# Hybrid delta-rule and gated-recurrence token block with a feed-forward layer

A Trainium2 kernel in Tile, and a series of changes to it. Each change is traced through the code, then its result is given.

The kernel projects 256 tokens head by head: weights arrive by DMA into "w" tiles, `split` turns them into a rounded part and a remainder, and the tensor engine accumulates their products in PSUM. For the first eight heads gdn_mix builds decayed key products in PA, gdn_invert inverts their 16-wide diagonal blocks on GpSimd, and the generator gdn_solve extends the inverse to Y and applies it to V. Calls of `step` advance gdn_solve between projection matmuls, so that its small products interleave with the heads that follow. The mixed heads go to yTa and yTb for the output projection, and a feed-forward layer uses plain products and seven-product sum schemes. Dependencies recorded per tile, and the slots of each tag, order the engines.

## The inputs

The reference program's inputs, by name, type and shape:

~~~text
x: float32 [1, 256, 2048]
w_in: float32 [1, 2048, 8208]
conv_w: float32 [1, 4, 3072]
gdn_a_log: float32 [1, 8]
gdn_dt_bias: float32 [1, 8]
gdn_norm_w: float32 [1, 128]
hgrn_lb_logits: float32 [2, 1024]
hgrn_norm_w: float32 [1, 128]
w_out: float32 [1, 2048, 2048]
norm_mix_w: float32 [1, 2048]
norm_ffn_w: float32 [1, 2048]
w_ff1: float32 [1, 2048, 8192]
w_ff2: float32 [1, 8192, 2048]
norm_final_w: float32 [2048]
~~~

## The kernel

This version passes the check below. Parts that the changes do not touch are left out, as marked.

~~~python
from contextlib import ExitStack
import concourse.bass as bass
import concourse.tile as tile
from concourse import mybir
from concourse._compat import with_exitstack
F32 = mybir.dt.float32
F32R = mybir.dt.float32r
AF = mybir.ActivationFunctionType
ALU = mybir.AluOpType
AX = mybir.AxisListType
PSUM = bass.MemoryType.PSUM
DRAM = bass.MemoryType.DRAM
P = 128
T = 256
D = 2048
KT = D // P
DFF = 8192
NH = 8
CH = 64
EPS = 1e-6
NKEEP = 130
LEVELS = (32, 16, 8, 4, 2)
NL = len(LEVELS)
NM = NL + 1
_CONST_COLS = {}
def _constants():
# ... lines 27 to 36 left out
    for n, m in enumerate(LEVELS[1:] + (1,)):
        hm[:, n if m > 1 else NM - 1] = (a // (2 * m) == b // (2 * m)) & (a % (2 * m) < m) & (b % (2 * m) >= m)
    hm[:, NM - 2] = a == b
    parts = {
# ... lines 41 to 43 left out
        "ones": np.ones((P, P)),
        "upper": same & (i <= j),
        "m0": m0,
        "m1": m1,
# ... lines 48 to 56 left out
    for name, v in parts.items():
        _CONST_COLS[name] = (at, at + v.shape[1])
        at += v.shape[1]
        cols.append(np.asarray(v, np.float32))
    return np.ascontiguousarray(np.concatenate(cols, 1))
RB, UB, MXB = 2, 1, 2
SOLVE_AT, INVERT_AT = 3, 7
@with_exitstack
def hybrid_block(ctx: ExitStack, tc: tile.TileContext, x, xt, w_in, w_ab, params, w_out, w_ff1, w_ff2,
                 norm_final_w, consts, out):
    nc = tc.nc
    PE, ACT, DVE, POOL, SP = nc.tensor, nc.scalar, nc.vector, nc.gpsimd, nc.sync
    def view(ap, off, dims):
        return bass.AP(ap.tensor, ap.offset + off, [list(ap.ap[0])] + [list(d) for d in dims])
    nc.scalar.preload_act_table_set("natural_log_exp_and_others")
    cpool = ctx.enter_context(tc.tile_pool(name="cpool", bufs=1))
    wpool = ctx.enter_context(tc.tile_pool(name="wpool", bufs=4))
    spool = ctx.enter_context(tc.tile_pool(name="spool", bufs=3))
    bpool = ctx.enter_context(tc.tile_pool(name="bpool", bufs=1))
    dpool = ctx.enter_context(tc.tile_pool(name="dpool", bufs=1, space=DRAM))
    yctx = ExitStack()
    hpool = yctx.enter_context(tc.tile_pool(name="hpool", bufs=1))
    ypool = yctx.enter_context(tc.tile_pool(name="ypool", bufs=1))
    NYA = 12
    yTa = ypool.tile([P, NYA, 2 * T], F32R, tag="yT", name="yTa")
    mctx = ExitStack()
    mp = mctx.enter_context(tc.tile_pool(name="mp", bufs=1))
    psP = mctx.enter_context(tc.tile_pool(name="psP", bufs=2, space=PSUM))
    psM = mctx.enter_context(tc.tile_pool(name="psM", bufs=MXB, space=PSUM))
    def wtile():
        return wpool.tile([P, 2048], F32, tag="w", name="w")
    def acc_p(tag):
        return psP.tile([P, 512], F32, tag=tag, name="acc")
    def mx(name):
        return psM.tile([P, 512], F32, tag="mx", name=name)
    def sv(name):
        return psM.tile([P, 512], F32, tag="sv", name=name, bufs=4 - MXB)
    last_lo = [None]
    def split(w, n, hi=None, lo=None, pieces=1, eng=DVE):
        if hi is None:
            hi = spool.tile([P, n], F32R, tag="hi", name="hi")
            lo = spool.tile([P, n], F32R, tag="lo", name="lo")
        if pieces == 1:
            ACT.copy(hi, w)
            last_lo[0] = eng.tensor_tensor(out=lo, in0=w, in1=hi.bitcast(F32), op=ALU.subtract)
        else:
            for i in range(pieces):
                s = slice(i * n // pieces, (i + 1) * n // pieces)
                split(w[:, s], None, hi[:, s], lo[:, s], eng=eng)
        return hi, lo
    big = hpool.tile([P, 2 * D], F32, tag="h", name="big")
    x3 = big.rearrange("p (k t) -> p k t", k=KT)
    cst = cpool.tile([P, NKEEP], F32, tag="cst", name="cst")
    cst_a = mp.tile([P, consts.shape[1] - NKEEP], F32, tag="cst", name="cst_a")
    prm = cpool.tile([P, NPARAM], F32, tag="prm", name="prm")
    w_first = [wtile() for _ in range(2)]
    ACT.dma_start(prm, params)
    def load(eng, dst, src, pieces):
        for a, b in pieces:
            eng.append((dst[:, a:b], src[:, a:b]))
# ... lines 117 to 123 left out
    wab = mp.tile([P, KT, 16], F32, tag="Xt", name="wab")
    def C(name):
        a, b = _CONST_COLS[name]
        return cst[:, a:b] if b <= NKEEP else cst_a[:, a - NKEEP:b - NKEEP]
# ... lines 128 to 131 left out
    xT = bpool.tile([P, KT, 2 * T], F32R, tag="xT", name="xT")
    rB = cpool.tile([P, T], F32, tag="rB", name="rB")
    junk = mp.tile([P, 1024], F32, tag="big", name="junk")
    sums = mp.tile([P, 1024], F32, tag="u", name="sums")
    def to_T(dst, k, pt, wcol):
        ACT.activation(dst[:, k, 0:T], pt, AF.Copy, scale=wcol)
        DVE.scalar_tensor_tensor(out=dst[:, k, T:2 * T], in0=pt, scalar=wcol,
                                 in1=dst[:, k, 0:T].bitcast(F32), op0=ALU.mult, op1=ALU.subtract)
# ... lines 140 to 145 left out
    ones_r = cpool.tile([P, P], F32R, tag="ones_r", name="ones_r")
    def squares(c, after):
        t = junk if c else sums
        DVE.tensor_copy(t[:, 0:1], after)
        ACT.activation(t, big[:, c * 1024:(c + 1) * 1024], AF.Square)
        if c:
            DVE.tensor_tensor(out=sums, in0=sums, in1=junk, op=ALU.add)
        if c == 3:
            DVE.tensor_copy(ones_r[:, 0:1], after)
            DVE.tensor_copy(ones_r, ones)
    gnw = cpool.tile([P, 4], F32, tag="gnw", name="gnw")
    rcol = gnw[:, 2:4]
    def row_scales():
        for n in (512, 256):
            DVE.tensor_tensor(out=sums[:, 0:n], in0=sums[:, 0:n], in1=sums[:, n:2 * n], op=ALU.add)
        prb = mx("prb")
        PE.matmul(prb[:, 0:T], lhsT=ones, rhs=sums[:, 0:T], start=True, stop=True)
        for hf in range(2):
            PE.matmul(prb[:, T + hf:T + hf + 1], lhsT=sums[:, hf * P:(hf + 1) * P], rhs=ones[:, 0:1],
                      start=True, stop=True)
        ACT.activation(rB, prb[:, 0:T], AF.Ln, bias=eps, scale=1.0 / D)
        ACT.activation(rB, rB, AF.Exp, scale=-0.5)
        ACT.activation(rcol, prb[:, T:T + 2], AF.Ln, bias=eps, scale=1.0 / D)
        ACT.activation(rcol, rcol, AF.Exp, scale=-0.5)
    par = cpool.tile([P, 6, NH], F32, tag="par", name="par")
    lb, oml = par[:, 0, :], par[:, 1, :]
    def sigmoid_parts(u, r, n):
        ACT.activation(u, r, AF.Abs)
        ACT.activation(u, u, AF.Exp, scale=-1.0)
        ACT.activation(u, u, AF.Ln, bias=1.0)
    def parameters():
        l0, l1 = cols[:, 34:42], cols[:, 42:50]
        DVE.tensor_tensor(out=par[:, 2, :], in0=l0, in1=l1, op=ALU.max)
        DVE.tensor_tensor(out=par[:, 3, :], in0=l0, in1=par[:, 2, :], op=ALU.subtract)
        DVE.tensor_tensor(out=par[:, 4, :], in0=l1, in1=par[:, 2, :], op=ALU.subtract)
        ACT.activation(par[:, 3:5, :], par[:, 3:5, :], AF.Exp)
        DVE.tensor_tensor(out=par[:, 5, :], in0=par[:, 3, :], in1=par[:, 4, :], op=ALU.add)
        DVE.reciprocal(par[:, 5, :], par[:, 5, :])
        DVE.tensor_tensor(out=lb, in0=par[:, 3, :], in1=par[:, 5, :], op=ALU.mult)
        DVE.tensor_scalar(oml, lb, -1.0, 1.0, ALU.mult, ALU.add)
        DVE.tensor_scalar(gnw[:, 0:1], cols[:, 32:33], float(P) ** -0.5, None, ALU.mult)
        DVE.tensor_copy(gnw[:, 1:2], cols[:, 33:34])
    gate = cpool.tile([P, 2, 16], F32, tag="gate", name="gate")
    nsc = cpool.tile([P, 6, NH], F32, tag="nsc", name="nsc")
    def gates():
        ab = spool.tile([P, KT, 2, 16], F32R, tag="hi", name="ab")
        split(wab, None, ab[:, :, 0, :], ab[:, :, 1, :])
        pab = mx("pab")
        for k in range(KT):
            PE.matmul(pab[0:32, :], lhsT=ab[:, k].rearrange("p s c -> p (s c)"), rhs=xT[:, k, :],
                      start=(k == 0), stop=(k == KT - 1))
        abt = mp.tile([32, 2 * T], F32, tag="uz", name="abt")
        DVE.tensor_tensor(out=abt.rearrange("p (a t) -> p a t", a=2), in0=pab[0:32, :].rearrange("p (a t) -> p a t", a=2),
                          in1=rB[0:32, :].unsqueeze(1).to_broadcast([32, 2, T]), op=ALU.mult)
        pg = mx("pg")
        for hf in range(2):
            for part in range(2):
                c = part * T + hf * P
                PE.matmul(pg[:, hf * 16:(hf + 1) * 16], lhsT=abt[:, c:c + P], rhs=C("sel")[0:32, :],
                          start=(part == 0), stop=(part == 1))
        raw = mp.tile([P, 2, 16], F32, tag="raw", name="raw")
        u = mp.tile([P, 2, 16], F32, tag="gu", name="gu")
        pgv = pg[:, 0:32].rearrange("p (f c) -> p f c", f=2)
        DVE.tensor_tensor(out=raw[:, :, 0:NH], in0=pgv[:, :, 0:NH],
                          in1=hp[:, 1, :].unsqueeze(1).to_broadcast([P, 2, NH]), op=ALU.add)
        DVE.tensor_copy(raw[:, :, NH:], pgv[:, :, NH:])
        sigmoid_parts(u, raw, 32)
        ea = mp.tile([P, NH], F32, tag="ea", name="ea")
        ACT.activation(ea, hp[:, 0, :], AF.Exp)
        sp = mp.tile([P, 2, NH], F32, tag="sp", name="sp")
        DVE.scalar_tensor_tensor(out=sp, in0=raw[:, :, 0:NH], scalar=0.0, in1=u[:, :, 0:NH], op0=ALU.max, op1=ALU.add)
        DVE.scalar_tensor_tensor(out=gate[:, :, 0:NH], in0=sp, scalar=-1.0,
                                 in1=ea.unsqueeze(1).to_broadcast([P, 2, NH]), op0=ALU.mult, op1=ALU.mult)
        DVE.scalar_tensor_tensor(out=u[:, :, NH:], in0=raw[:, :, NH:], scalar=0.0, in1=u[:, :, NH:],
                                 op0=ALU.min, op1=ALU.subtract)
        ACT.activation(gate[:, :, NH:], u[:, :, NH:], AF.Exp)
        pn = mx("pn")
        g0, g1 = gate[:, 0, 0:NH], gate[:, 1, 0:NH]
        def red(n, *terms):
            for i, (m, g) in enumerate(terms):
                PE.matmul(pn[:, n * NH:(n + 1) * NH], lhsT=m, rhs=g, start=(i == 0), stop=(i == len(terms) - 1))
        red(0, (C("m0"), g0))
        red(1, (C("m1"), g0))
        red(2, (C("m2"), g0))
        red(3, (C("m2"), g0), (ones[0:CH], gate[0:CH, 1, 0:NH]))
        red(4, (C("m0"), g1))
        red(5, (C("m1"), g1))
        DVE.tensor_copy(nsc.rearrange("p a h -> p (a h)"), pn[:, 0:48])
        pr = mx("pgr")
        for hf in range(2):
            PE.matmul(pr[0:NH, hf * P:(hf + 1) * P], lhsT=gate[:, hf, 0:NH], rhs=C("upper"), start=True, stop=True)
        gr = mp.tile([NH, T], F32, tag="A", name="gr")
        ACT.copy(gr, pr[0:NH, 0:T])
        POOL.dma_start(scr_g, gr)
    tiles = [0]
    held_back = []
    between = []
    def step(ins):
        for it in between[:1]:
            with tc.issue_after(ins.ins) if ins is not None else ExitStack():
                if next(it, True):
                    between.remove(it)
    def w_next():
# ... lines 249 to 253 left out
        if n == 2:
            for c in range(4):
                SP.dma_start(w[:, c * 512:(c + 1) * 512], w_in[n][:, c * 512:(c + 1) * 512])
        else:
            SP.dma_start(w, w_in[n])
        if n == 3:
# ... lines 260 to 263 left out
    def halves_of(w, n):
        for q in range(2):
            hi, lo = split(w[:, q * 1024:(q + 1) * 1024], 1024, pieces=2 if n < 3 else 1)
            if n in (2, 3):
                squares(2 * (n - 2) + q, lo[:, 0:1].bitcast(F32))
            yield q, hi, lo
    def project(dsts, eng, bank):
        ng = len(dsts)
        accs = [bank() for _ in range(ng)]
        for kh in range(ng):
            w, n = w_next()
            for q, hi, lo in halves_of(w, n):
                hi = hi.rearrange("p (k g c) -> p k g c", g=ng, c=P)
                lo = lo.rearrange("p (k g c) -> p k g c", g=ng, c=P)
                for kk in range(8 // ng):
                    k = (2 * kh + q) * (8 // ng) + kk
                    for g in range(ng):
                        PE.matmul(accs[g], lhsT=hi[:, kk, g, :], rhs=xT[:, k, :], start=(k == 0), stop=False)
                        mm = PE.matmul(accs[g][:, T:], lhsT=lo[:, kk, g, :], rhs=xT[:, k, 0:T],
                                       start=False, stop=(k == KT - 1))
                    step(mm)
        for g in range(ng):
            lot = mp.tile([P, T], F32, tag="lot", name="lot", bufs=2)
            ACT.copy(lot, accs[g][:, T:])
            if n < 3:
                DVE.tensor_tensor(out=dsts[g], in0=accs[g][:, 0:T], in1=lot, op=ALU.add)
                held_back.append(dsts[g])
            else:
                DVE.tensor_tensor(out=lot, in0=accs[g][:, 0:T], in1=lot, op=ALU.add)
                eng.tensor_tensor(out=dsts[g], in0=lot, in1=rB, op=ALU.mult)
    tok = [None]
    def project_tokens(c):
        if c == 0:
            tok[0] = [acc_p("tok") for _ in range(2)]
        accs = tok[0]
        w, n = w_next()
        for q, hi, lo in halves_of(w, n):
            for kk in range(2):
                k = c * 4 + q * 2 + kk
                cs = slice(kk * 512, (kk + 1) * 512)
                for hf in range(2):
                    for a, ww in ((0, hi), (T, hi), (0, lo)):
                        mm = PE.matmul(accs[hf], lhsT=xT[:, k, a + hf * P:a + hf * P + P], rhs=ww[:, cs],
                                       start=(k == 0 and a == 0 and ww is hi), stop=(k == KT - 1 and ww is lo))
                    step(mm)
        if n == 3:
            row_scales()
            for dst in held_back:
                POOL.tensor_tensor(out=dst, in0=dst, in1=rB, op=ALU.mult)
    def tokens_out(dst):
        for hf in range(2):
            ACT.activation(dst[:, hf, :], tok[0][hf], AF.Copy, scale=rcol[:, hf:hf + 1])
    def silu(Z):
        u = mp.tile([P, 512], F32, tag="uz", name="uz")
        if len(Z.shape) == 3:
            u = u.rearrange("p (a c) -> p a c", a=2)
        sigmoid_parts(u, Z, 512)
        DVE.scalar_tensor_tensor(out=u, in0=Z, scalar=0.0, in1=u, op0=ALU.min, op1=ALU.subtract)
        ACT.activation(u, u, AF.Exp)
        DVE.tensor_tensor(out=Z, in0=Z, in1=u, op=ALU.mult)
    PA0 = big[:, 0:5 * 768].rearrange("p (n a t) -> p n a t", n=5, a=2)
    PA1 = mp.tile([P, 3, 2, 384], F32, tag="PA1", name="PA1")
    def PA(hd):
        return PA0[:, hd] if hd < 5 else PA1[:, hd - 5]
    V = mp.tile([P, NH, 2, P], F32, tag="V", name="V")
    SZ = mp.tile([P, 2, 2, 512], F32, tag="SZ", name="SZ")
    scr_g = dpool.tile([NH, T], F32, tag="scr_g", name="scr_g")
    scr_a = dpool.tile([NH, 2, 4, 32, 32], F32, tag="scr_a", name="scr_a")
    HB = 16
    scr_x = dpool.tile([NH * 8, 2, HB * HB], F32, tag="scr_x", name="scr_x")
    def gdn_project(hd):
        pre = mp.tile([P, 4, T], F32, tag="gx", name="pre").rearrange("p a t -> p (a t)")[:, 0:3 * (T + 3)]
        pre = pre.rearrange("p (a t) -> p a t", a=3)
        POOL.memset(pre[:, :, 0:3], 0.0)
        project((pre[:, 0, 3:], pre[:, 1, 3:]), POOL, lambda: acc_p("acc"))
        project((pre[:, 2, 3:],), POOL, lambda: sv("accv"))
        project_tokens(hd % 4)
        if hd % 4 == 3:
            tokens_out(SZ[:, hd // 4])
            for hf in range(2):
                silu(SZ[:, hd // 4, hf])
        return pre
    def gdn_mix(hd, pre):
        R = mp.tile([P, 3, T], F32, tag="R", name="R", bufs=RB)
        for i in range(3):
            def wc(j):
                n = j * 24 + i * 8 + hd
                return cw[:, n:n + 1]
# ... lines 352 to 355 left out
        u = mp.tile([P, 3, T], F32, tag="u", name="u", bufs=UB)
        sigmoid_parts(u, R, 3 * T)
        DVE.scalar_tensor_tensor(out=u, in0=R, scalar=0.0, in1=u, op0=ALU.min, op1=ALU.subtract)
        ACT.activation(u, u, AF.Exp)
        DVE.tensor_tensor(out=R, in0=R, in1=u, op=ALU.mult)
# ... lines 361 to 364 left out
        shi = mp.tile([P, 2 * T], F32R, tag="Xn", name="shi")
        slo = mp.tile([P, 2 * T], F32R, tag="Yd", name="slo")
        ACT.activation(shi, R[:, 0:2, :].rearrange("p a t -> p (a t)"), AF.Square)
        DVE.tensor_tensor(out=u[:, 0:2, :], in0=R[:, 0:2, :], in1=R[:, 0:2, :], op=ALU.mult)
        POOL.tensor_tensor(out=slo, in0=u[:, 0:2, :].rearrange("p a t -> p (a t)"), in1=shi.bitcast(F32), op=ALU.subtract)
        pss = mx("pss")
        PE.matmul(pss, lhsT=ones_r, rhs=shi, start=True, stop=False)
        PE.matmul(pss, lhsT=ones_r, rhs=slo, start=False, stop=True)
        ri = u[:, 0:2, :].rearrange("p a t -> p (a t)")
        ACT.activation(ri, pss, AF.Ln, bias=eps)
        ACT.activation(ri, ri, AF.Exp, scale=-0.5)
        qk = R[:, 0:2, :]
        DVE.tensor_tensor(out=qk, in0=qk, in1=u[:, 0:2, :], op=ALU.mult)
        big2 = mp.tile([P, 1024], F32, tag="big", name="dt")
        dt, pg = big2[:, 0:384], big2[:, 512:512 + T]
        POOL.dma_start(pg, scr_g[hd:hd + 1, :].to_broadcast([P, T]))
        DVE.tensor_tensor(out=dt[:, 0:T].rearrange("p (a t) -> p a t", t=CH),
                          in0=pg[:, 0:T].rearrange("p (a t) -> p a t", t=CH),
                          in1=nsc[:, 0:4, hd:hd + 1].to_broadcast([P, 4, CH]), op=ALU.add)
        DVE.tensor_tensor(out=dt[:, T:384].rearrange("p (a t) -> p a t", t=CH),
                          in0=pg[:, P:T].rearrange("p (a t) -> p a t", t=CH),
                          in1=nsc[:, 4:6, hd:hd + 1].to_broadcast([P, 2, CH]), op=ALU.add)
        dd = view(dt, 0, [[256, 2], [1, P]])
        DVE.tensor_tensor(out=dd, in0=dd, in1=C("causal").unsqueeze(1).to_broadcast([P, 2, P]), op=ALU.add)
        ACT.activation(dt, dt, AF.Exp)
        pk0, pk1 = mx("pk0"), mx("pk1")
        PE.matmul(pk0, lhsT=R[:, 1, 0:P], rhs=qk.rearrange("p a t -> p (a t)"), start=True, stop=True)
        PE.matmul(pk1[:, 0:T], lhsT=R[:, 1, P:T], rhs=R[:, 0:2, P:T], start=True, stop=True)
        for s, pk, n in ((0, pk0, T), (1, pk1, P)):
            o0 = s * T
            DVE.scalar_tensor_tensor(out=PA(hd)[:, :, o0:o0 + n],
                                     in0=pk[:, 0:2 * n].rearrange("p (a t) -> p a t", a=2),
                                     scalar=gate[:, s, NH + hd:NH + hd + 1],
                                     in1=dt[:, o0:o0 + n].unsqueeze(1).to_broadcast([P, 2, n]),
                                     op0=ALU.mult, op1=ALU.mult)
        for b in range(4):
            POOL.dma_start(scr_a[hd, :, b].rearrange("t s c -> s t c"),
                          view(PA(hd)[32 * b:32 * b + 32, 1, :], 32 * b, [[256, 2], [1, 32]]))
    yTb = {}
    def yT(k, a, b):
        return yTa[:, k, a:b] if k < NYA else yTb[0][:, k - NYA, a:b]
    def finish_heads(h0, nh, po, sz, group, scale, bank):
        if h0 >= NYA and not yTb:
            yTb[0] = ypool.tile([P, 2 * NH - NYA, 2 * T], F32R, tag="yb", name="yTb")
        ss = mp.tile([P, 2, nh], F32, tag=f"ss{nh}", name="ss")
        sq = mp.tile([P, P], F32, tag=f"fsq{nh}", name="fsq")
# ... lines 411 to 427 left out
    NB = 2 * NH
    def gdn_invert():
        X = mp.tile([P, HB, HB], F32, tag="X", name="X")
# ... lines 431 to 433 left out
        tmp = mp.tile([P, 64], F32, tag="Xt", name="Xt")
        POOL.affine_select(out=X, in_=X, compare_op=ALU.is_gt, fill=0.0, base=0, pattern=[[-1, HB], [1, HB]],
                           channel_multiplier=0)
        POOL.memset(view(X[:, 0, 0:1], 0, [[HB + 1, HB]]), 1.0)
        for j in range(HB - 1):
            nr, ncol = HB - 1 - j, j + 1
            t3 = tmp[:, 0:nr * ncol].rearrange("p (i m) -> p i m", i=nr)
            POOL.tensor_tensor(out=t3, in0=X[:, j, j + 1:].unsqueeze(2).to_broadcast([P, nr, ncol]),
                               in1=X[:, j, 0:ncol].unsqueeze(1).to_broadcast([P, nr, ncol]), op=ALU.mult)
            POOL.tensor_tensor(out=X[:, j + 1:, 0:ncol], in0=X[:, j + 1:, 0:ncol], in1=t3, op=ALU.subtract)
        POOL.affine_select(out=X, in_=X, compare_op=ALU.is_ge, fill=0.0, base=0, pattern=[[1, HB], [-1, HB]],
                           channel_multiplier=0)
        for n in range(2):
            POOL.dma_start(scr_x[:, n], X[64 * n:64 * n + 64].rearrange("p i m -> p (i m)"))
        Xq = mp.tile([P, NB, HB], F32, tag="Xt", name="Xq")
        for n in range(2):
            POOL.dma_start(Xq[64 * n:64 * n + 64], bass.AP(scr_x.tensor, scr_x.offset + n * 64 * HB,
                                                           [[HB, 64], [8 * HB * HB, NB], [1, HB]]))
        return Xq
    def gdn_solve(Xq):
        Xn = mp.tile([P, NB, 32], F32, tag="Xn", name="Xn")
        Yd = mp.tile([P, NB, 32], F32, tag="Yd", name="Yd")
        for n in range(2):
            DVE.tensor_scalar(Xn[:, :, n * HB:(n + 1) * HB], Xq, C("half")[:, n:n + 1], None, ALU.mult)
        DVE.transpose(Yd.rearrange("p a m -> p (a m)"), Xn.rearrange("p a m -> p (a m)"))
        yield
        pQ = sv("pQ")
        pq = [pQ[:, 256 * n:256 * n + 256].rearrange("p (i m) -> p i m", m=HB) for n in range(2)]
        Q4 = [slice(32 * b, 32 * b + 32) for b in range(4)]
        for i in range(NB):
            for b, r in enumerate(Q4):
                PE.matmul(pq[0][r, i, :], lhsT=PA(i // 2)[r, 1, i % 2 * T + 32 * b:i % 2 * T + 32 * b + 32],
                          rhs=Xn[r, i, 0:HB], start=True, stop=True, tile_position=(32 * b, 32 * b))
            if i % 2:
                yield
        Pm = mp.tile([P, NB, HB], F32, tag="Xt", name="Pm")
        ACT.activation(Pm, pq[0], AF.Copy, scale=C("half")[:, 2:3])
        for _ in range(4):
            yield
        for i in range(NB):
            for b, r in enumerate(Q4):
                PE.matmul(pq[1][r, i, :], lhsT=Yd[r, i, :], rhs=Pm[r, i, :], start=True, stop=True,
                          tile_position=(32 * b, 32 * b))
            if i % 2:
                yield
        DVE.tensor_tensor(out=Xn[:, :, 0:HB], in0=pq[1], in1=Xn[:, :, 0:HB], op=ALU.add)
        DVE.transpose(Yd.rearrange("p a m -> p (a m)"), Xn.rearrange("p a m -> p (a m)"))
        Y = ypool.tile([P, NB, P], F32, tag="yb", name="Y")
        XP = mp.tile([P, NB, 64], F32, tag="X", name="XP")
        X6, P6 = XP[0:64], XP
        POOL.memset(Y, 0.0)
        POOL.memset(X6, 0.0)
        for b in range(4):
            DVE.tensor_copy(Y[32 * b:32 * b + 32, :, 32 * b:32 * b + 32], Yd[32 * b:32 * b + 32])
        for b in range(2):
            DVE.tensor_copy(X6[32 * b:32 * b + 32, :, 32 * b:32 * b + 32], Xn[32 * b:32 * b + 32])
        def amat(i, rows, c):
            hd, t = divmod(i, 2)
            return PA(hd)[rows, 1, t * T + c.start:t * T + c.stop]
        pP, pX = sv("pP"), sv("pX")
        Pn = Xn
        LH = [(64 * u, 64 * u + 32, slice(64 * u, 64 * u + 32), slice(64 * u + 32, 64 * u + 64)) for u in range(2)]
        for _ in range(5):
            yield
        for i in range(NB):
            for lo_, hi_, L_, H_ in LH:
                PE.matmul(pP[H_, 32 * i:32 * i + 32], lhsT=amat(i, L_, H_), rhs=Xn[L_, i, :],
                          start=True, stop=True, tile_position=(lo_, hi_))
            if i % 4 == 3:
                yield
        for lo_, hi_, L_, H_ in LH:
            ACT.activation(Pn[H_].rearrange("p a m -> p (a m)"), pP[H_, :], AF.Copy, scale=-1.0)
        for _ in range(3):
            yield
        for i in range(NB):
            for lo_, hi_, L_, H_ in LH:
                PE.matmul(pP[L_, 32 * i:32 * i + 32], lhsT=Pn[H_, i, :], rhs=Yd[H_, i, :],
                          start=True, stop=True, tile_position=(hi_, lo_))
            if i % 4 == 3:
                yield
        for lo_, hi_, L_, H_ in LH:
            DVE.tensor_copy(Y[L_, :, H_], pP[L_, :].rearrange("p (a m) -> p a m", m=32))
        for i in range(NB):
            PE.matmul(pX[32:64, 32 * i:32 * i + 32], lhsT=Yd[32:64, i, :], rhs=Pn[32:64, i, :],
                      start=True, stop=True, tile_position=(32, 32))
            if i % 4 == 3:
                yield
        ACT.copy(X6[32:64, :, 0:32], pX[32:64, :].rearrange("p (a m) -> p a m", m=32))
        for _ in range(3):
            yield
        for half in range(2):
            pp = sv("pp")
            hs = slice(8 * half, 8 * half + 8)
            for n in range(8):
                i = 8 * half + n
                PE.matmul(pp[64:128, 64 * n:64 * n + 64], lhsT=amat(i, slice(0, 64), slice(64, 128)), rhs=X6[:, i, :],
                          start=True, stop=True, tile_position=(0, 64))
                if n % 4 == 3:
                    yield
            ACT.activation(P6[64:128, hs].rearrange("p a m -> p (a m)"), pp[64:128, :], AF.Copy, scale=-1.0)
            for _ in range(3):
                yield
            for n in range(8):
                i = 8 * half + n
                PE.matmul(pp[0:64, 64 * n:64 * n + 64], lhsT=P6[64:128, i, :], rhs=Y[64:128, i, 64:128],
                          start=True, stop=True, tile_position=(64, 0))
                if n % 4 == 3:
                    yield
            DVE.tensor_copy(Y[0:64, hs, 64:128], pp[0:64, :].rearrange("p (a m) -> p a m", m=64))
        for q in range(NH // 4):
            hs = slice(4 * q, 4 * q + 4)
            pw = sv("pw0")
            for n in range(4):
                hd = 4 * q + n
                PE.matmul(pw[:, n * P:(n + 1) * P], lhsT=Y[:, 2 * hd, :], rhs=V[:, hd, 0, :], start=True, stop=True)
                if n % 2:
                    yield
            ACT.copy(V[:, hs, 0, :], pw.rearrange("p (a e) -> p a e", a=4))
            pr = sv("pr")
            for n in range(4):
                hd = 4 * q + n
                PE.matmul(pr[:, n * P:(n + 1) * P], lhsT=PA(hd)[:, 1, P:T], rhs=V[:, hd, 0, :], start=True, stop=True)
                if n % 2:
                    yield
            DVE.tensor_tensor(out=V[:, hs, 1, :], in0=V[:, hs, 1, :], in1=pr.rearrange("p (a e) -> p a e", a=4),
                              op=ALU.subtract)
            pw = sv("pw1")
            for n in range(4):
                hd = 4 * q + n
                PE.matmul(pw[:, n * P:(n + 1) * P], lhsT=Y[:, 2 * hd + 1, :], rhs=V[:, hd, 1, :], start=True, stop=True)
                if n % 2:
                    yield
            ACT.copy(V[:, hs, 1, :], pw.rearrange("p (a e) -> p a e", a=4))
        for pair in range(NH // 2):
            po = sv("po").rearrange("p (f c) -> p f c", f=2)
            for n in range(2):
                hd, c = 2 * pair + n, slice(n * P, (n + 1) * P)
                PE.matmul(po[:, 0, c], lhsT=PA(hd)[:, 0, 0:P], rhs=V[:, hd, 0, :], start=True, stop=True)
                PE.matmul(po[:, 1, c], lhsT=PA(hd)[:, 0, P:T], rhs=V[:, hd, 0, :], start=True, stop=False)
                PE.matmul(po[:, 1, c], lhsT=PA(hd)[:, 0, T:384], rhs=V[:, hd, 1, :], start=False, stop=True)
                yield
            finish_heads(2 * pair, 2, po, SZ[:, pair // 2, :, pair % 2 * T:pair % 2 * T + T], 0, 1.0 / P, sv)
            yield
    ig = [None]
    def hgrn_project(hd):
        R = mp.tile([P, 3, T], F32, tag="R", name="R", bufs=RB)
# ... lines 580 to 585 left out
        if hd % 2 == 1:
            ig[0] = mp.tile([P, 2, 512], F32, tag="ig", name="ig", bufs=2)
# ... lines 588 to 590 left out
    def hgrn_mix(hd, R):
# ... lines 592 to 594 left out
        u = mp.tile([P, 3, T], F32, tag="u", name="u", bufs=UB)
# ... lines 596 to 601 left out
        gx = mp.tile([P, 4, T], F32, tag="gx", name="gx")
# ... lines 603 to 608 left out
        BIG = 2.0 ** 63
# ... lines 610 to 616 left out
        E = mp.tile([P, NL + 2, T], F32, tag="big", name="E")
# ... lines 618 to 627 left out
        ec = mp.tile([P, 4], F32, tag="ec", name="ec")
# ... lines 629 to 637 left out
        L = mp.tile([P, 2, 2, CH], F32, tag="L", name="L")
# ... lines 639 to 669 left out
        rd = mp.tile([P, 2, 32], F32, tag="rd", name="rd")
        DVE.tensor_reduce(out=rd, in_=md.rearrange("p t n c -> p t c n"), op=ALU.add, axis=AX.X)
        A = mp.tile([P, 384], F32, tag="A", name="A")
# ... lines 673 to 706 left out
    psA = ctx.enter_context(tc.tile_pool(name="psA", bufs=4, space=PSUM))
    psB = ctx.enter_context(tc.tile_pool(name="psB", bufs=4, space=PSUM))
    def acc_a():
        return psA.tile([P, 512], F32, tag="acc", name="acc")
    def acc_b():
        return psB.tile([P, 512], F32, tag="accb", name="accb")
    wp2 = ctx.enter_context(tc.tile_pool(name="wp2", bufs=2, side="right"))
    tq = ctx.enter_context(tc.tile_pool(name="tq", bufs=1, side="right"))
    t1 = ExitStack()
    tp = t1.enter_context(tc.tile_pool(name="tp", bufs=1, side="right"))
    pairs = [0]
    def split_pair(w):
        n = pairs[0] = pairs[0] + 1
        pool, t = (spool, "") if n % 5 < 3 else (wp2, "2")
        return split(w, None, *[pool.tile([P, 1024], F32R, tag=p + t, name=p + t) for p in ("hi", "lo")])
    KP = KT // 2
    SUMS = ((2, 4, 6), (1, 2, 4, 6))
    WITH_SUMS = (2, 1, 4, 6)
    sets = bpool.tile([P, 8192], F32R, tag="xT", name="sets")
    sets2 = tp.tile([P, 3 * 1792], F32R, tag="s2", name="sets2")
    plain = [kp for kp in range(KP) if kp not in SUMS[0]]
    def a_plain(kp):
        n = plain.index(kp)
        return sets[:, n * 1024:(n + 1) * 1024].rearrange("p (k s) -> p k s", k=2)
    def a_sums(kp):
        n = WITH_SUMS.index(kp)
        t, at = (sets2, (n - 1) * 1792) if n else (sets, 6144)
        return t[:, at:at + 1792].rearrange("p (s n t) -> p s n t", s=2, n=7)
    h = hpool.tile([P, 2 * D], F32, tag="h", name="h").rearrange("p (f c) -> p f c", f=2)
    scr_h = dpool.tile([2, P, D], F32, tag="scr_h", name="scr_h")
# ... lines 737 to 739 left out
    op = octx.enter_context(tc.tile_pool(name="op", bufs=1))
    sqj = op.tile([P, 1024], F32, tag="sqj", name="sqj")
    fs = cpool.tile([P, 16], F32, tag="fs", name="fs")
    fills = []
    def fill(n=1):
        for _ in range(n):
            if fills:
                fills.pop(0)()
    def blocks(kp, acc):
# ... lines 749 to 759 left out
        X = op.tile([P, 8, P], F32, tag="X", name="X", bufs=2)
# ... lines 761 to 796 left out
    NF = DFF // P
    NG = NF // 2
    NGR = 8
    gt = []
    def g(kp):
        return gt[kp // (NG // 2)][:, kp % (NG // 2)]
    AT = ((1, 0), (2, 3))
    def product(dst, a, b, start, stop):
        (ah, al), (bh, bl) = a, b
        PE.matmul(dst, lhsT=ah, rhs=bh, start=start, stop=False)
        PE.matmul(dst, lhsT=al, rhs=bh, start=False, stop=False)
        PE.matmul(dst, lhsT=ah, rhs=bl, start=False, stop=stop)
    def halves(hl):
        return [[t[:, c * 512:(c + 1) * 512] for t in hl] for c in range(2)]
    def turn(ng, n, src, acc):
        half, hf = n // 2, n % 2
        pt = acc()
        for c in range(4):
            PE.transpose(pt[:, c * P:(c + 1) * P], src[:, c * P:(c + 1) * P], ident)
        kp = 4 * ng + 2 * half
        ACT.activation(view(g(kp), (0 if hf else P), [[4 * P, 2], [3 * P if hf else P, 2], [1, P]]),
                       pt.rearrange("p (a k t) -> p a k t", a=2, k=2), AF.Square)
    def plain_quad(E, A, B, first, last, n_fill=0, last3=False):
        def one(n, kk):
            hf, c = divmod(n, 2)
            product(E[n], A(kk, hf), B[kk][c], first and kk == 0, (last or last3 and n == 3) and kk == 1)
        for n, kk in [(n, kk) for n in range(4) for kk in range(2)] if last else \
                [(n, kk) for kk in range(2) for n in range(4)]:
            one(n, kk)
            if (n, kk) == (3, 0):
                fill(n_fill)
    def plain_weights(w):
        B12, B11 = halves(split_pair(w[:, 0:1024]))
        B21, B22 = halves(split_pair(w[:, 1024:2048]))
        return (B11, B12), (B21, B22)
    def sum_quad(E, M, A, w, a0, z0):
        TT = tq.tile([P, 2048], F32, tag="TT", name="TT")
        B = [w[:, c * 512:(c + 1) * 512] for c in range(4)]
# ... lines 835 to 842 left out
        B11 = [tq.tile([P, 512], F32R, tag=t, name=t) for t in ("hi4", "lo4")]
        split(B[1], None, *B11)
        p1, p5, p6, p7 = M
        for dst, a, b in ((E[0], 1, B21), (E[1], 6, B22), (p5, 3, B1), (p7, 5, B3), (p6, 4, B2), (E[2], 2, B4),
                          (p1, 0, B11)):
            m = a in (0, 3, 4, 5)
            product(dst, A[a], b, a0 and m, z0 and m)
    def joins(M):
        p1, p5, p6, p7 = M
        C4 = cp.tile([P, 4, 512], F32, tag="C", name="C4")
        ACT.copy(C4[:, 0], p1)
        DVE.tensor_tensor(out=C4[:, 1], in0=p6, in1=C4[:, 0], op=ALU.add)
        DVE.tensor_tensor(out=C4[:, 2], in0=p5, in1=C4[:, 1], op=ALU.add)
        DVE.tensor_tensor(out=C4[:, 3], in0=p7, in1=C4[:, 2], op=ALU.add)
        DVE.tensor_tensor(out=C4[:, 1], in0=p7, in1=C4[:, 1], op=ALU.add)
        return C4
    c1 = ExitStack()
    for ng in range(NGR):
        bank_e, bank_m = (acc_a, acc_b) if ng % 2 == 0 else (acc_b, acc_a)
        E = [bank_e() for _ in range(4)]
        M = None
        with_sums = SUMS[min(ng, 1)]
        for kp in range(KP):
            w = wtile()
            SP.dma_start(w, w_ff1[ng * KP + kp])
            if kp not in with_sums:
                st = a_plain(kp)
                plain_quad(E, lambda kk, hf: [st[:, kk, c + hf * P:c + hf * P + P] for c in (0, T)], plain_weights(w),
                           kp == 0, kp == KP - 1, 0 if kp == 0 else 2)
                if kp == 0:
                    fill(4 if 1 in with_sums else 2)
                if ng == 0 and kp == 1:
                    for hf in range(2):
# ... lines 876 to 881 left out
                    fp = ctx.enter_context(tc.tile_pool(name="fp", bufs=1))
                    gt += [fp.tile([P, NG // 2, 4 * P], F32, tag=f"g{i}", name=f"g{i}") for i in range(2)]
                    cp = c1.enter_context(tc.tile_pool(name="cp", bufs=1))
                continue
            if M is None:
                M = [bank_m() for _ in range(4)]
            st = a_sums(kp)
            sum_quad(E, M, [(st[:, 0, n, :], st[:, 1, n, :]) for n in range(7)], w, kp == with_sums[0],
                     kp == with_sums[-1])
            if kp == with_sums[-1]:
# ... lines 892 to 897 left out
    f2 = ctx.enter_context(tc.tile_pool(name="f2", bufs=1, side="right"))
    tail = bpool.tile([P, 8192], F32, tag="xT", name="tail")
# ... lines 900 to 903 left out
    fin = cpool.tile([P, 12], F32, tag="fin", name="fin")
    sqf = f2.tile([P, 512], F32, tag="sqf", name="sqf")
    o = [o0, None]
    NP = 5
    DVE.memset(fin, 0.0)
    def weighted(hf, a, b):
        DVE.scalar_tensor_tensor(out=o[hf][:, a:b], in0=h[:, hf, a:b], scalar=float(D) ** 0.5, in1=nfw[:, a:b],
                                 op0=ALU.mult, op1=ALU.mult)
    def piece(hf, n, a, b, acc, with_o=True):
        hv = h[:, hf, a:b]
        DVE.scalar_tensor_tensor(out=hv, in0=acc, scalar=fs[:, 6 + hf:7 + hf], in1=hv, op0=ALU.mult, op1=ALU.add)
        ACT.activation(sqf[:, 0:b - a], hv, AF.Square, accum_out=fin[:, hf * NP + n:hf * NP + n + 1])
        if with_o:
            weighted(hf, a, b)
    def row_rstd(hf, n, last):
        s = fin[:, 2 * NP + hf:2 * NP + hf + 1]
        DVE.tensor_reduce(out=s, in_=fin[:, hf * NP:hf * NP + n], op=ALU.add, axis=AX.X)
        DVE.tensor_scalar(s, s, D * EPS, None, ALU.add)
        def go():
            r = fin[:, hf * NP + last:hf * NP + last + 1]
            DVE.tensor_tensor(out=r, in0=r, in1=s, op=ALU.add)
            POOL.tensor_tensor(out=r, in0=r, in1=C("nhalf"), op=ALU.pow)
            return r
        return go
    def scaled(hf, eng, a, b, s):
        if eng is ACT:
            ACT.activation(h[:, hf, a:b], o[hf][:, a:b], AF.Copy, scale=s)
        else:
            DVE.tensor_scalar(h[:, hf, a:b], o[hf][:, a:b], s, None, ALU.mult)
        (ACT if eng is ACT else SP).dma_start(out[0, hf * P:(hf + 1) * P, a:b], h[:, hf, a:b])
    SUMS2 = (2, 5, 8, 11, 14, 17, 20, 23, 26, 28)
    TAIL = 2
    KP2 = NF // 2
    def a2_plain(kp):
        gs = f2.tile([P, 2, 4, P], F32R, tag="gs", name="gs", bufs=3)
        split(g(kp).rearrange("p (n t) -> p n t", n=4), None, gs[:, 0], gs[:, 1])
        return lambda kk, hf: (gs[:, 0, AT[kk][hf]], gs[:, 1, AT[kk][hf]])
    def a2_sums(kp):
        X, S = g(kp).rearrange("p (n t) -> p n t", n=4), f2.tile([P, 4, P], F32, tag="S", name="S")
        DVE.tensor_tensor(out=S[:, 0], in0=X[:, 0], in1=X[:, 3], op=ALU.add)
        DVE.tensor_tensor(out=S[:, 1], in0=S[:, 0], in1=X[:, 1], op=ALU.subtract)
        DVE.tensor_tensor(out=S[:, 2], in0=X[:, 1], in1=X[:, 0], op=ALU.subtract)
        DVE.tensor_tensor(out=S[:, 3], in0=X[:, 2], in1=S[:, 1], op=ALU.subtract)
        st = f2.tile([P, 2, 7, P], F32R, tag="st", name="st")
        split(X[:, 1:4], None, st[:, 0, 0:3], st[:, 1, 0:3])
        split(S, None, st[:, 0, 3:7], st[:, 1, 3:7])
        return [(st[:, 0, n], st[:, 1, n]) for n in range(7)]
    def add_to_h(hf, a, part):
        hv = h[:, hf, a:a + 512]
        DVE.scalar_tensor_tensor(out=hv, in0=part, scalar=fs[:, 6 + hf:7 + hf], in1=hv, op0=ALU.mult, op1=ALU.add)
    for q in range(2):
        bank_e, bank_m = bank_m, bank_e
        E = [bank_e() for _ in range(4)]
        M = None
        held = []
        for kp in range(KP2):
            w = wtile()
            SP.dma_start(w, w_ff2[q * KP2 + kp])
            if kp in SUMS2:
                if M is None:
                    M = [bank_m() for _ in range(4)]
                sum_quad(E, M, a2_sums(kp), w, kp == SUMS2[0], kp == SUMS2[-1])
                if kp == SUMS2[-1]:
# ... lines 967 to 969 left out
                    if q == 1:
                        c1.close()
                        o[1] = ctx.enter_context(tc.tile_pool(name="op2", bufs=1)).tile([P, D], F32, tag="o1", name="o1")
                        weighted(1, 0, 1024)
                continue
            A, B = a2_plain(kp), plain_weights(w)
# ... lines 976 to 981 left out
        def finish(n, c0=0, cols=512, bank=None):
            hf, c = divmod(n, 2)
            for kp, A, B in held:
                for kk in range(2):
                    bh, bl = B[kk][c]
                    if bank is None:
                        product(E[n], A(kk, hf), (bh, bl), False, kp == KP2 - 1 and kk == 1)
                    else:
                        product(bank, A(kk, hf), (bh[:, c0:c0 + cols], bl[:, c0:c0 + cols]),
                                kp == KP2 - TAIL and kk == 0, kp == KP2 - 1 and kk == 1)
# ... lines 992 to 1016 left out
NPARAM = 162
def _laid_out(i):
    import numpy as np
    w = i["w_in"][0]
    def pair(a, b):
        return np.stack([w[:, c:c + P].reshape(2, 8, P, P) for c in (a, b)], 3).transpose(0, 2, 1, 3, 4).reshape(2, P, 2048)
    def tokens(v):
        return v.reshape(4, 4, P, 512).transpose(0, 2, 1, 3).reshape(4, P, 2048)
    G, H = NH * P, NH * P * 4 + 16
# ... lines 1026 to 1036 left out
    def columns(a):
        return a.reshape(-1, P).T
# ... lines 1039 to 1054 left out
def kernel(**inputs):
# ... lines 1056 to 1062 left out
    for name, a in _laid_out({n: _np.asarray(v) for n, v in inputs.items()}).items():
        a = _np.ascontiguousarray(a)
        arrays[f"in_{name}_dram"] = a
        args.append(nc.dram_tensor(f"in_{name}_dram", a.shape, _mybir.dt.from_np(a.dtype), kind="ExternalInput").ap())
    args.append(nc.dram_tensor("out_0_dram", (1, T, D), F32, kind="ExternalOutput").ap())
# ... lines 1068 to 1072 left out
~~~

## The check

Each version is built for the chip and then run in the instruction-level simulator with its race detector on. The run must end, and the outputs must be finite and agree with the reference within bounds. A version can fail by a data race (a PSUM bank conflict among them), a semaphore race, a deadlock, NaN or inf, wrong values, a read of memory that it has not written, or a refusal by the build. The simulator fills memory that was never written with NaN and refuses most reads of bytes that still belong to an earlier tile. Tile gives a tile its slot at its first write; tiles of one tag take their slots in the order in which the code first writes them, while other ready work may be reordered; a deadlock over slots is found when the kernel is built.

## Change 1, to the kernel above

~~~diff
--- before.py
+++ after.py
@@ -187,6 +187,7 @@
         DVE.tensor_copy(gnw[:, 1:2], cols[:, 33:34])
     gate = cpool.tile([P, 2, 16], F32, tag="gate", name="gate")
     nsc = cpool.tile([P, 6, NH], F32, tag="nsc", name="nsc")
+    first_g = []
     def gates():
         ab = spool.tile([P, KT, 2, 16], F32R, tag="hi", name="ab")
         split(wab, None, ab[:, :, 0, :], ab[:, :, 1, :])
@@ -237,6 +238,8 @@
         gr = mp.tile([NH, T], F32, tag="A", name="gr")
         ACT.copy(gr, pr[0:NH, 0:T])
         POOL.dma_start(scr_g, gr)
+        PE.matmul(pr[:, T:2 * T], lhsT=C("upper")[0:1, 0:P], rhs=gr[0:1, :], start=True, stop=True)
+        first_g.append(pr[:, T:2 * T])
     tiles = [0]
     held_back = []
     between = []
@@ -377,7 +380,10 @@
         DVE.tensor_tensor(out=qk, in0=qk, in1=u[:, 0:2, :], op=ALU.mult)
         big2 = mp.tile([P, 1024], F32, tag="big", name="dt")
         dt, pg = big2[:, 0:384], big2[:, 512:512 + T]
-        POOL.dma_start(pg, scr_g[hd:hd + 1, :].to_broadcast([P, T]))
+        if hd:
+            POOL.dma_start(pg, scr_g[hd:hd + 1, :].to_broadcast([P, T]))
+        else:
+            pg = first_g[0]
         DVE.tensor_tensor(out=dt[:, 0:T].rearrange("p (a t) -> p a t", t=CH),
                           in0=pg[:, 0:T].rearrange("p (a t) -> p a t", t=CH),
                           in1=nsc[:, 0:4, hd:hd + 1].to_broadcast([P, 4, CH]), op=ALU.add)
@@ -861,7 +867,7 @@
         bank_e, bank_m = (acc_a, acc_b) if ng % 2 == 0 else (acc_b, acc_a)
         E = [bank_e() for _ in range(4)]
         M = None
-        with_sums = SUMS[min(ng, 1)]
+        with_sums = SUMS[int(0 < ng < NGR - 1)]
         for kp in range(KP):
             w = wtile()
             SP.dma_start(w, w_ff1[ng * KP + kp])
@@ -931,7 +937,7 @@
         else:
             DVE.tensor_scalar(h[:, hf, a:b], o[hf][:, a:b], s, None, ALU.mult)
         (ACT if eng is ACT else SP).dma_start(out[0, hf * P:(hf + 1) * P, a:b], h[:, hf, a:b])
-    SUMS2 = (2, 5, 8, 11, 14, 17, 20, 23, 26, 28)
+    SUMS2 = (4, 7, 10, 12, 15, 18, 20, 23, 26, 28)
     TAIL = 2
     KP2 = NF // 2
     def a2_plain(kp):
~~~

The change fills head 0's gate row by a matmul of row 0 of C("upper") with gr into the upper half of pr, and alters two schedules of summed products. Two things are to be checked: whether pr keeps its "mx" slot until gdn_mix(0) has read it, and whether C("upper")[0:1, 0:P] holds one in every column.

`pr` holds one of two "mx" slots. pss takes the other, and in the code the additions into dt read pg, here `pr[:, T:2 * T]`, before pk0 and pk1 are first written. The slot lasts until the read.

The matmul contracts one row, so partition p receives row 0 of gr times entry (0, p) of "upper", which is `same & (i <= j)`. In gates, red(3) adds `(ones[0:CH], gate[0:CH, 1, 0:NH])` to the term of red(2): the running sums made with "upper" restart after CH = 64 tokens. Row 0 is therefore one in columns 0 to 63 and zero in 64 to 127.

Partitions 64 to 127 of pg are zero. gate is minus sp times ea, so running sums are negative, and dt should be the sum at t minus the sum at the source token. Without the first, dt is positive inside that token's chunk and its exponential exceeds one. PA(0) takes these entries into gdn_invert, where up to 15 rounds multiply them into t3 on tag "Xt", until fp32 overflows.

Verdict: it produces NaN or inf.

Result: the version produced NaN or inf.

~~~text
NonfiniteError: Xt_2301 has 9 nonfinite elements, 0.11160714285714285%
~~~

## Change 2, to the kernel above

This one passes the check and is taken as given; a later change starts from it.

~~~diff
--- before.py
+++ after.py
@@ -303,9 +303,8 @@
                 cs = slice(kk * 512, (kk + 1) * 512)
                 for hf in range(2):
                     for a, ww in ((0, hi), (T, hi), (0, lo)):
-                        mm = PE.matmul(accs[hf], lhsT=xT[:, k, a + hf * P:a + hf * P + P], rhs=ww[:, cs],
-                                       start=(k == 0 and a == 0 and ww is hi), stop=(k == KT - 1 and ww is lo))
-                    step(mm)
+                        PE.matmul(accs[hf], lhsT=xT[:, k, a + hf * P:a + hf * P + P], rhs=ww[:, cs],
+                                  start=(k == 0 and a == 0 and ww is hi), stop=(k == KT - 1 and ww is lo))
         if n == 3:
             row_scales()
             for dst in held_back:
@@ -456,7 +455,6 @@
         for n in range(2):
             DVE.tensor_scalar(Xn[:, :, n * HB:(n + 1) * HB], Xq, C("half")[:, n:n + 1], None, ALU.mult)
         DVE.transpose(Yd.rearrange("p a m -> p (a m)"), Xn.rearrange("p a m -> p (a m)"))
-        yield
         pQ = sv("pQ")
         pq = [pQ[:, 256 * n:256 * n + 256].rearrange("p (i m) -> p i m", m=HB) for n in range(2)]
         Q4 = [slice(32 * b, 32 * b + 32) for b in range(4)]
@@ -464,18 +462,12 @@
             for b, r in enumerate(Q4):
                 PE.matmul(pq[0][r, i, :], lhsT=PA(i // 2)[r, 1, i % 2 * T + 32 * b:i % 2 * T + 32 * b + 32],
                           rhs=Xn[r, i, 0:HB], start=True, stop=True, tile_position=(32 * b, 32 * b))
-            if i % 2:
-                yield
         Pm = mp.tile([P, NB, HB], F32, tag="Xt", name="Pm")
         ACT.activation(Pm, pq[0], AF.Copy, scale=C("half")[:, 2:3])
-        for _ in range(4):
-            yield
         for i in range(NB):
             for b, r in enumerate(Q4):
                 PE.matmul(pq[1][r, i, :], lhsT=Yd[r, i, :], rhs=Pm[r, i, :], start=True, stop=True,
                           tile_position=(32 * b, 32 * b))
-            if i % 2:
-                yield
         DVE.tensor_tensor(out=Xn[:, :, 0:HB], in0=pq[1], in1=Xn[:, :, 0:HB], op=ALU.add)
         DVE.transpose(Yd.rearrange("p a m -> p (a m)"), Xn.rearrange("p a m -> p (a m)"))
         Y = ypool.tile([P, NB, P], F32, tag="yb", name="Y")
~~~

## Change 3, to the kernel above

~~~diff
--- before.py
+++ after.py
@@ -516,11 +516,7 @@
         for i in range(NB):
             PE.matmul(pX[32:64, 32 * i:32 * i + 32], lhsT=Yd[32:64, i, :], rhs=Pn[32:64, i, :],
                       start=True, stop=True, tile_position=(32, 32))
-            if i % 4 == 3:
-                yield
         ACT.copy(X6[32:64, :, 0:32], pX[32:64, :].rearrange("p (a m) -> p a m", m=32))
-        for _ in range(3):
-            yield
         for half in range(2):
             pp = sv("pp")
             hs = slice(8 * half, 8 * half + 8)
@@ -528,17 +524,11 @@
                 i = 8 * half + n
                 PE.matmul(pp[64:128, 64 * n:64 * n + 64], lhsT=amat(i, slice(0, 64), slice(64, 128)), rhs=X6[:, i, :],
                           start=True, stop=True, tile_position=(0, 64))
-                if n % 4 == 3:
-                    yield
             ACT.activation(P6[64:128, hs].rearrange("p a m -> p (a m)"), pp[64:128, :], AF.Copy, scale=-1.0)
-            for _ in range(3):
-                yield
             for n in range(8):
                 i = 8 * half + n
                 PE.matmul(pp[0:64, 64 * n:64 * n + 64], lhsT=P6[64:128, i, :], rhs=Y[64:128, i, 64:128],
                           start=True, stop=True, tile_position=(64, 0))
-                if n % 4 == 3:
-                    yield
             DVE.tensor_copy(Y[0:64, hs, 64:128], pp[0:64, :].rearrange("p (a m) -> p a m", m=64))
         for q in range(NH // 4):
             hs = slice(4 * q, 4 * q + 4)
@@ -546,8 +536,6 @@
             for n in range(4):
                 hd = 4 * q + n
                 PE.matmul(pw[:, n * P:(n + 1) * P], lhsT=Y[:, 2 * hd, :], rhs=V[:, hd, 0, :], start=True, stop=True)
-                if n % 2:
-                    yield
             ACT.copy(V[:, hs, 0, :], pw.rearrange("p (a e) -> p a e", a=4))
             pr = sv("pr")
             for n in range(4):
~~~

The change removes the yields of gdn_solve from the pX products through the first pw0 products, so that stretch is issued in one step. Two things are to be checked: whether each product reads X6, P6 and Y only after the copies that fill them, and whether pX, pp and pw get "sv" slots without a circular wait.

The order of lines inside gdn_solve is unchanged; 4 + 3 + 14 + 4 = 25 yields go. `ACT.copy(X6[32:64, :, 0:32]` follows the 16 pX products and precedes the pp products that read `X6[:, i, :]`. The activation into `P6[64:128, hs]` follows those and precedes the products that read `P6[64:128, i, :]`. The block `Y[64:128, i, 64:128]` was filled from Yd and pP before pX. The copy into `Y[0:64, hs, 64:128]` precedes pw: q = 0 reads indices 0 to 6, inside half 0, and q = 1 reads 8 to 14, inside half 1. Each pair is a recorded dependency, and its wait is placed with or without a yield.

"sv" has two slots. pX is last read by the copy into X6, each pp by the copy into Y, and the first pw by the copy into V, always ahead of the next tile's first product. The generator needs one slot. `tc.issue_after` puts these products behind a matmul already issued.

Verdict: it passes the check.

Result: the version passed the check.

## Change 4, on top of change 2

~~~diff
--- before.py
+++ after.py
@@ -187,6 +187,7 @@
         DVE.tensor_copy(gnw[:, 1:2], cols[:, 33:34])
     gate = cpool.tile([P, 2, 16], F32, tag="gate", name="gate")
     nsc = cpool.tile([P, 6, NH], F32, tag="nsc", name="nsc")
+    first_g = []
     def gates():
         ab = spool.tile([P, KT, 2, 16], F32R, tag="hi", name="ab")
         split(wab, None, ab[:, :, 0, :], ab[:, :, 1, :])
@@ -237,6 +238,8 @@
         gr = mp.tile([NH, T], F32, tag="A", name="gr")
         ACT.copy(gr, pr[0:NH, 0:T])
         POOL.dma_start(scr_g, gr)
+        PE.matmul(pr[:, T:2 * T], lhsT=ones_r[0:1, :].bitcast(F32), rhs=gr[0:1, :], start=True, stop=True)
+        first_g.append(pr[:, T:2 * T])
     tiles = [0]
     held_back = []
     between = []
@@ -279,9 +282,8 @@
                     k = (2 * kh + q) * (8 // ng) + kk
                     for g in range(ng):
                         PE.matmul(accs[g], lhsT=hi[:, kk, g, :], rhs=xT[:, k, :], start=(k == 0), stop=False)
-                        mm = PE.matmul(accs[g][:, T:], lhsT=lo[:, kk, g, :], rhs=xT[:, k, 0:T],
-                                       start=False, stop=(k == KT - 1))
-                    step(mm)
+                        PE.matmul(accs[g][:, T:], lhsT=lo[:, kk, g, :], rhs=xT[:, k, 0:T],
+                                  start=False, stop=(k == KT - 1))
         for g in range(ng):
             lot = mp.tile([P, T], F32, tag="lot", name="lot", bufs=2)
             ACT.copy(lot, accs[g][:, T:])
@@ -462,12 +464,18 @@
             for b, r in enumerate(Q4):
                 PE.matmul(pq[0][r, i, :], lhsT=PA(i // 2)[r, 1, i % 2 * T + 32 * b:i % 2 * T + 32 * b + 32],
                           rhs=Xn[r, i, 0:HB], start=True, stop=True, tile_position=(32 * b, 32 * b))
+            if i % 2:
+                yield
         Pm = mp.tile([P, NB, HB], F32, tag="Xt", name="Pm")
         ACT.activation(Pm, pq[0], AF.Copy, scale=C("half")[:, 2:3])
+        for _ in range(4):
+            yield
         for i in range(NB):
             for b, r in enumerate(Q4):
                 PE.matmul(pq[1][r, i, :], lhsT=Yd[r, i, :], rhs=Pm[r, i, :], start=True, stop=True,
                           tile_position=(32 * b, 32 * b))
+            if i % 2:
+                yield
         DVE.tensor_tensor(out=Xn[:, :, 0:HB], in0=pq[1], in1=Xn[:, :, 0:HB], op=ALU.add)
         DVE.transpose(Yd.rearrange("p a m -> p (a m)"), Xn.rearrange("p a m -> p (a m)"))
         Y = ypool.tile([P, NB, P], F32, tag="yb", name="Y")
@@ -853,7 +861,7 @@
         bank_e, bank_m = (acc_a, acc_b) if ng % 2 == 0 else (acc_b, acc_a)
         E = [bank_e() for _ in range(4)]
         M = None
-        with_sums = SUMS[min(ng, 1)]
+        with_sums = SUMS[int(0 < ng < NGR - 1)]
         for kp in range(KP):
             w = wtile()
             SP.dma_start(w, w_ff1[ng * KP + kp])
@@ -923,7 +931,7 @@
         else:
             DVE.tensor_scalar(h[:, hf, a:b], o[hf][:, a:b], s, None, ALU.mult)
         (ACT if eng is ACT else SP).dma_start(out[0, hf * P:(hf + 1) * P, a:b], h[:, hf, a:b])
-    SUMS2 = (2, 5, 8, 11, 14, 17, 20, 23, 26, 28)
+    SUMS2 = (4, 7, 10, 12, 15, 18, 20, 23, 26, 28)
     TAIL = 2
     KP2 = NF // 2
     def a2_plain(kp):
~~~

The change removes the step call from project, restores most yields in gdn_solve, fills head 0's gate row by a matmul into pr, and alters two schedules of summed products. Two things are to be checked: whether pr keeps its "mx" slot until gdn_mix(0) has read it, and whether gdn_solve is advanced so that Y is written and released before yTb takes tag "yb".

`pr` holds one of two "mx" slots, and its upper half is written from gr after the ACT copy has read the lower. pss uses the other slot, and in the code the additions into dt read pg before pk0 and pk1 are first written. That place holds.

`step` advances `between`. The version it starts from called it from project, and the diff takes that call out. No projection matmul now advances gdn_solve, so finish_heads for heads from NYA = 12 on comes first in the code. There yTb takes tag "yb" of ypool, whose bufs=1 gives one slot. `POOL.memset(Y, 0.0)` comes behind it and waits.

yTb is free only after its readers, which reach it through yT in the output projection. That contraction covers all 16 heads, and rows 0 to 7 of yTa come from `finish_heads(2 * pair, 2, po,` at the end of gdn_solve, after V has been multiplied by Y. So Y waits on yTb, yTb on the projection, the projection on yTa's rows, and those rows on Y: one slot and two tiles, and nothing moves.

Verdict: it deadlocks.

Result: the version deadlocked.

~~~text
DeadlockException: Deadlock detected!
Tile h_4890 (needed by I-4892, InstDMACopy from kernel.py::738) is waiting for a slot of tag 'h' (without tag= or offset=, a tile's tag is its name) of pool 'hpool' (bufs=1); all of that tag's slots are held by big_86.
Tile Y_4595 (needed by I-4597, InstMemset from kernel.py::484) is waiting for a slot of tag 'yb' of pool 'ypool' (bufs=1); all of that tag's slots are held by yTb_3771.
Tile w_5073 (needed by I-5074, InstDMACopy from kernel.py::774) is waiting for a slot of tag 'w' (without tag= or offset=, a tile's tag is its name) of pool 'wpool' (bufs=4); all of that tag's slots are held by w_4937, w_4971, w_5005, w_5039.
[cut]
~~~
